# A change to a kernel

A Trainium2 kernel in Tile. Each change is traced through the code before it is run; then its result is given, and at the end why.

## The inputs

From the reference program:

~~~python
D_MODEL = 1024
BATCH = 1
SEQ = 1024
DEPTH = 2
DEC_BATCH = 8
DEC_SEQ = 1
PAST_LEN = 512
PAGE_SIZE = 128
N_MIXERS = 2
N_A_LAYERS = (DEPTH + 1) // 2
N_B_LAYERS = DEPTH // 2
CHUNK = 128
D_SGU = D_MODEL
SGU_GROUPS = 8
SGU_GROUP_DIM = D_SGU // SGU_GROUPS
N_HEADS = 8
HEAD_DIM = D_MODEL // N_HEADS
N_KV_HEADS = 2
KV_GROUP = N_HEADS // N_KV_HEADS
N_IDX_HEADS = 8
IDX_DIM = 64
TOPK_MAX = 256
Q_BLOCK = 128
Q_COLS = N_HEADS * HEAD_DIM
KV_COLS = N_KV_HEADS * HEAD_DIM
QI_COLS = N_IDX_HEADS * IDX_DIM
PROJ_B = Q_COLS + 2 * KV_COLS + QI_COLS + IDX_DIM + N_IDX_HEADS
D_FF = 2816
CONV_W = 3
ALPHA = (2 * DEPTH) ** 0.25
BETA = (8 * DEPTH) ** -0.25
LN_EPS = 1e-5
N_MOD = 6
kernel_name = 'hybrid_sgu_dsa_convglu_step'
~~~

The reference program's inputs, by name, type and shape:

~~~text
x_prompt: float32 [1, 1024, 1024]
x_sample: float32 [8, 1, 1024]
cache_k: float32 [1, 40, 128, 2, 128]
cache_v: float32 [1, 40, 128, 2, 128]
cache_kidx: float32 [1, 40, 128, 64]
state_conv: float32 [2, 8, 2, 2816]
page_table: int32 [8, 4]
c_prompt: float32 [1, 1024]
c_sample: float32 [8, 1024]
w_ada: float32 [2, 1024, 6144]
b_ada: float32 [2, 6144]
ln_g: float32 [2, 2, 1024]
ln_b: float32 [2, 2, 1024]
sgu_w_in: float32 [1, 1024, 2048]
sgu_b_in: float32 [1, 2048]
sgu_norm_g: float32 [1, 1024]
sgu_norm_b: float32 [1, 1024]
sgu_w_s: float32 [1, 8, 128, 128]
sgu_b_s: float32 [1, 8, 128]
sgu_w_out: float32 [1, 1024, 1024]
dsa_w_in: float32 [1, 1024, 2120]
dsa_w_out: float32 [1, 1024, 1024]
ffn_w_up: float32 [2, 1024, 5632]
ffn_conv_w: float32 [2, 3, 2816]
ffn_conv_b: float32 [2, 2816]
ffn_w_down: float32 [2, 2816, 1024]
~~~

## The kernel

This version passes the check below. Parts that the changes do not touch are left out, as marked.

~~~python
from collections import deque
from contextlib import ExitStack
import concourse.bass as bass
import concourse.tile as tile
from concourse import mybir
from concourse._compat import with_exitstack
F32 = mybir.dt.float32
F32R = mybir.dt.float32r
I32 = mybir.dt.int32
BF = mybir.dt.bfloat16
AF = mybir.ActivationFunctionType
OP = mybir.AluOpType
AX = mybir.AxisListType
D = 1024
KT = 8
NPT = 1024
NB = 8
T = NPT + NB
F = 2816
FT = 22
ALPHA = 4.0 ** 0.25
EPS = 1e-5
CH = [(0, 384), (384, 384), (768, 264)]
NEG = -1.0e30
BIG = 3.0e38
SCALE = 128 ** -0.5
KEEP_P = 256
KEEP_S = 128
NS = 513
SLOT = 1032
PUMP = (3, 4, 4)
PKV, PQ, PL = 7, 8, 2
PLAN = [("V1", "V", (2, 4)), ("A1", "A", (3, 5)), ("V2", "V", (7,)), ("A2", "A", (6, "s"))]
WV, WA = 2, 2
SPIN = [(1, 1), (3, 3), (2, 2), (1, 1)]
LAG = (3, 3, 3, 2, 2, 2, 2, 2)
U0 = 3
SAT = (6, 0)
QE = "GV"
KEEP = (3, 3)
SEVEN = (0, 1)
TH = 344
S0 = 4
DP = (0, 2, 2, 2, 3, 3, 3, 3, 3, 3, 0)
TB = (1, 4, 7)
# ... lines 46 to 52 left out
):
    nc = tc.nc
    V, A, G, PE, SP = nc.vector, nc.scalar, nc.gpsimd, nc.tensor, nc.sync
    big = ctx.enter_context(tc.tile_pool(name="big", bufs=1))
    rpool = ctx.enter_context(tc.tile_pool(name="rp", bufs=1))
    tp = ctx.enter_context(tc.tile_pool(name="tp", bufs=1))
    wp = ctx.enter_context(tc.tile_pool(name="wp", bufs=4))
    raws = ctx.enter_context(tc.tile_pool(name="raws", bufs=3))
    sm = ctx.enter_context(tc.tile_pool(name="sm", bufs=1))
    dram = ctx.enter_context(tc.tile_pool(name="dram", bufs=1, space=bass.MemoryType.DRAM))
    psum = ctx.enter_context(tc.tile_pool(name="psum", bufs=4, space=bass.MemoryType.PSUM))
    BUFS = {"T": 13, "P": 2, "E": 2}
    def Tt(name, dt=F32, tag="T", n=SLOT):
        return tp.tile([128, n], dt, name=name, tag=tag, bufs=BUFS[tag])
    def bank(tag="A"):
        return psum.tile([128, 512], F32, name="ps" + tag, tag="ps" + tag)
    pin = [False]
    def pinned(i):
        if pin[0]:
            tc.keep_in_program_order(i)
    def mm(out, l, r, start, stop):
        pinned(PE.matmul(out, l, r, start=start, stop=stop))
    def mm3(out, w, x, first, last):
        mm(out, w[0], x[0], first, False)
        mm(out, w[0], x[1], False, False)
        mm(out, w[1], x[0], False, last)
    def mm3m(out, w, x, first, last):
        mm(out, w[0], x[0], first, False)
        mm(out, w[1], x[0], False, False)
        mm(out, w[0], x[1], False, last)
    def f(ap):
        return ap.bitcast(F32)
    def split(hi, lo, src, e_hi, e_lo):
        if e_hi == "A":
            A.activation(hi, src, AF.Copy)
        elif e_hi == "G":
            G.tensor_scalar(hi, src, 1.0, 0.0, op0=OP.mult, op1=OP.add)
        else:
            V.tensor_copy(hi, src)
        (V if e_lo == "V" else G).tensor_tensor(lo, src, f(hi), op=OP.subtract)
    def load_w(src, cols, pool=None, eng="GG", raw=None):
        n = KT * cols
        raw = raws.tile([128, SLOT], F32, name="raw", tag="raw") if raw is None else raw
        SP.dma_start(raw[:, :n].rearrange("p (k c) -> p k c", k=KT), src.rearrange("(k p) c -> p k c", p=128))
        if pool:
            hi, lo = Tt("whi", F32R, pool), Tt("wlo", F32R, pool)
        else:
            hi = wp.tile([128, SLOT], F32R, name="whi", tag="W")
            lo = wp.tile([128, SLOT], F32R, name="wlo", tag="W")
        split(hi[:, :n], lo[:, :n], raw[:, :n], eng[0], eng[1])
        return (hi[:, :n].rearrange("p (k c) -> p k c", k=KT), lo[:, :n].rearrange("p (k c) -> p k c", k=KT))
    def load_rows(src, pool=None, eng="GG"):
        raw = raws.tile([128, SLOT], F32, name="raw", tag="raw")
        SP.dma_start(raw[:, :1024], src)
        if pool:
            hi, lo = Tt("whi", F32R, pool[0]), Tt("wlo", F32R, pool[1])
        else:
            hi = wp.tile([128, SLOT], F32R, name="whi", tag="W")
            lo = wp.tile([128, SLOT], F32R, name="wlo", tag="W")
        split(hi[:, :1024], lo[:, :1024], raw[:, :1024], eng[0], eng[1])
        return hi, lo
    Hh = big.tile([128, KT, T], F32R, name="Hh")
    Hl = big.tile([128, KT, T], F32R, name="Hl")
    def load_half(src, j, eng):
        raw = raws.tile([128, SLOT], F32, name="raw", tag="raw")
        SP.dma_start(raw[:, :512].rearrange("p (k c) -> p k c", k=4),
                     src[512 * j:512 * j + 512, :].rearrange("(k p) c -> p k c", p=128))
        w = wp.tile([128, SLOT], F32R, name="wh", tag="W")
        split(w[:, 0:512], w[:, 512:1024], raw[:, :512], eng[0], eng[1])
        return [w[:, 512 * i:512 * i + 512].rearrange("p (k c) -> p k c", k=4) for i in range(2)]
    fq = deque()
    def pump(n=1):
        for _ in range(n):
            if fq:
                fq.popleft()()
    def drain():
        while fq:
            fq.popleft()()
    def dense(w, cols, c, tag="A"):
        c0, n = CH[c]
        b = bank(tag)
        for k in range(KT):
            mm3(b[:cols, :n], (w[0][:, k, :cols], w[1][:, k, :cols]), (Hh[:, k, c0:c0 + n], Hl[:, k, c0:c0 + n]),
                k == 0, k == KT - 1)
        return b
    def dense_half(w, j, c, b):
        c0, n = CH[c]
        for k in range(4):
            mm3(b[:, :n], (w[0][:, k, :], w[1][:, k, :]), (Hh[:, 4 * j + k, c0:c0 + n], Hl[:, 4 * j + k, c0:c0 + n]),
                j == 0 and k == 0, j == 1 and k == 3)
    def blocks_of(c):
        return [[0, 1, 2], [3, 4, 5], [6, 7, 8]][c]
    def ntok(j):
        return 128 if j < 8 else 8
    ident = sm.tile([128, 128], F32, name="ident")
# ... lines 148 to 150 left out
    mhalf = sm.tile([128, 1], F32, name="mhalf")
    V.memset(mhalf, -0.5)
    def tr(out, in_):
        PE.transpose(out, in_, ident[:in_.shape[0], :in_.shape[0]])
# ... lines 155 to 158 left out
    SCT = sm.tile([128, KT, 32], F32, name="SCT", tag="x1")
# ... lines 160 to 164 left out
    MOD = [sm.tile([128, 48, 9], F32, name=f"MOD{l}") for l in range(2)]
# ... lines 166 to 172 left out
    for src in rows:
        starts.append(NPAR)
        NPAR += src.shape[0]
    pLNG, pLNB, pBADA, pSBI, pSNG, pSNB, pCW, pCB = starts
    PAR = sm.tile([128, NPAR], F32, name="PAR")
    PROW = Tt("prow", tag="E")
    def load_params():
        r = 0
        for src in rows:
            n, s = src.shape[0], 0
            while s < n:
                m = min(n - s, 128 - r % 128)
                i = r // 128
                A.dma_start(PROW[r % 128:r % 128 + m, i * 128:(i + 1) * 128], src[s:s + m, :])
                s += m
                r += m
    def turn_params():
        b = bank("B")
        for i in range((NPAR + 127) // 128):
            m = min(128, NPAR - i * 128)
            tr(b[:, i * 128:i * 128 + m], PROW[:m, i * 128:(i + 1) * 128])
        A.activation(PAR, b[:, :NPAR], AF.Copy)
    def ada_round(L, r, mk):
        st = {}
        def load(k):
            rw = [mk(), mk()]
            for half in range(2):
                SP.dma_start(rw[half][:, :1024],
                             w_ada[L, k * 128:(k + 1) * 128, 2048 * r + 1024 * half:2048 * r + 1024 * half + 1024])
            return rw
        def times(k, rw):
            if k == 0:
                st["b"] = bank("B")
            for g in range(4):
                pinned(PE.matmul(st["b"][32 * g:32 * g + 32, :512], SCT[:, k, :], rw[g // 2][:, (g % 2) * 512:(g % 2 + 1) * 512],
                                 start=(k == 0), stop=(k == KT - 1), skip_group_check=True))
        def step(k, later=False):
            rw = load(k)
            if later:
                return lambda: times(k, rw)
            times(k, rw)
        def fin():
            S = mk()
            A.activation(S[:, :512], st["b"], AF.Copy)
            b2 = bank("B")
            for j in range(4):
                tr(b2[:, j * 128:(j + 1) * 128], S[:, j * 128:(j + 1) * 128])
            bb = PAR[:, pBADA + L * 48 + 16 * r:pBADA + L * 48 + 16 * r + 16].rearrange("p (g j) -> p g j", j=4)
            mo = MOD[L][:, 16 * r:16 * r + 16, :].rearrange("p (g j) c -> p g j c", j=4)
            src = b2.rearrange("p (j g c) -> p g j c", j=4, g=4)
            for g in range(4):
                V.tensor_tensor(mo[:, g], src[:, g, :, 0:9], bb[:, g].unsqueeze(2).to_broadcast([128, 4, 9]), op=OP.add)
        out = [lambda later=False, k=k: step(k, later) for k in range(KT)]
        out.append(lambda later=False: fin())
        return out
    def rawmk():
        return raws.tile([128, SLOT], F32, name="raw", tag="raw")
    XT = {}
    def newR(name, dt=F32):
        return [rpool.tile([128, KT, CH[c][1]], dt, name=f"{name}{c}", tag=f"R{c}") for c in range(3)]
    R = newR("R")
    def fetch_x(c):
        for j in blocks_of(c):
            XT[j] = rawmk() if c == 0 else Tt("xt")
            SP.dma_start(XT[j][:ntok(j), :D],
                         x_prompt[0, j * 128:(j + 1) * 128, :] if j < 8 else x_sample.rearrange("b s d -> (b s) d"))
    def turn_x(c):
        for k in range(KT):
            b = bank("A")
            for i, j in enumerate(blocks_of(c)):
                tr(b[:, i * 128:i * 128 + ntok(j)], XT[j][:ntok(j), k * 128:(k + 1) * 128])
            if k % 2:
                V.tensor_copy(R[c][:, k, :], b[:, :CH[c][1]])
            else:
                A.activation(R[c][:, k, :], b[:, :CH[c][1]], AF.Copy)
    def half_load(k, hh):
        w = Tt("adaw", tag="P" if k in (2, 5) else "T")
        SP.dma_start(w[:, :1024].rearrange("p (s c) -> p s c", s=2),
                     w_ada[0, k * 128:(k + 1) * 128, :2048].rearrange("p (s c) -> p s c", s=2)[:, :, 512 * hh:512 * hh + 512])
        return w
    def half_step(k, w, b):
        for g in range(4):
            PE.matmul(b[32 * g:32 * g + 32, :256], SCT[:, k, :], w[:, 256 * g:256 * g + 256], start=(k == 0), stop=(k == KT - 1),
                      skip_group_check=True)
    def half_end(hh, b):
        S = Tt("adas")
        A.activation(S[:, :256], b[:, :256], AF.Copy)
        b2 = bank("B")
        for j in range(2):
            tr(b2[:, j * 128:(j + 1) * 128], S[:, j * 128:(j + 1) * 128])
        bb = PAR[:, pBADA:pBADA + 16].rearrange("p (s h g j) -> p h j s g", s=2, h=2, g=2)[:, hh]
        mo = MOD[0][:, 0:16, :].rearrange("p (s h g j) c -> p h j s g c", s=2, h=2, g=2)[:, hh]
        src = b2[:, :256].rearrange("p (j s g c) -> p j s g c", j=2, s=2, g=2)
        for j in range(2):
            for i in range(2):
                V.tensor_tensor(mo[:, j, i], src[:, j, i, :, 0:9], bb[:, j, i].unsqueeze(2).to_broadcast([128, 2, 9]), op=OP.add)
# ... lines 269 to 271 left out
    def zload(i):
        if i < 16:
            m = zorder[i]
            pieces[i] = load_w(win[:, m * 128:(m + 1) * 128], 128, eng="AV" if i < 2 else "GG")
        elif i < 24:
            dt = i - 16
            pieces[i] = load_w(sgu_w_out[0][:, dt * 128:(dt + 1) * 128], 128, pool=["T", "E", None, "T", "T", "T", "T", "T"][dt])
    def mod(L, i):
        return MOD[L][:, 8 * i:8 * i + 8, :]
    def gates(L, i, name):
        gp = sm.tile([128, KT], F32, name=name, tag="gp")
        gs = sm.tile([128, KT, NB], F32, name=name + "s", tag="gs")
        V.tensor_scalar(gp, mod(L, i)[:, :, 0], 1.0, None, op0=OP.add)
        V.tensor_scalar(gs, mod(L, i)[:, :, 1:9], 1.0, None, op0=OP.add)
        return gp, gs
    def affine(L, i, lnix):
        Gp = sm.tile([128, KT], F32, name="Gp", tag="Gp")
        Bp = sm.tile([128, KT], F32, name="Bp", tag="Bp")
        Gs = sm.tile([128, KT, NB], F32, name="Gs", tag="Gs")
        Bs = sm.tile([128, KT, NB], F32, name="Bs", tag="Bs")
        ga = sm.tile([128, KT], F32, name="ga", tag="ga")
        ba = sm.tile([128, KT], F32, name="ba", tag="ba")
# ... lines 294 to 310 left out
    def apply(c, k, b, af, R, lo="G"):
# ... lines 312 to 314 left out
        ht = sm.tile([128, 384], F32, name="ht", tag="ht", bufs=2)
# ... lines 316 to 324 left out
    def rstd_of(b0, b1, n):
        st = sm.tile([128, 2, 6], F32, name="st", tag="st", bufs=3)
        mv = sm.tile([128, 4], F32, name="mv", tag="mv", bufs=3)
        V.bn_stats(st[:n, 0, :], b0[:n, :512])
        V.bn_stats(st[:n, 1, :], b1[:n, :512])
        V.bn_aggr(mv[:n, 0:2], st[:n].rearrange("p a b -> p (a b)"))
        G.tensor_scalar(mv[:n, 1:2], mv[:n, 1:2], 1.0, EPS, op0=OP.mult, op1=OP.add)
        G.tensor_tensor(mv[:n, 2:3], mv[:n, 1:2], mhalf[:n], op=OP.pow)
        G.tensor_scalar(mv[:n, 3:4], mv[:n, 0:1], mv[:n, 2:3], -1.0, op0=OP.mult, op1=OP.mult)
        return mv[:n, 2:3], mv[:n, 3:4], mv[:n, 0:1]
    def turned(src, j, tag):
        bb = [bank(tag), bank(tag)]
        for k in range(KT):
            tr(bb[k // 4][:ntok(j), (k % 4) * 128:(k % 4 + 1) * 128], src(k))
        return bb
    def norm_block(src, j, nt, tag="B"):
        n = ntok(j)
        bb = turned(src, j, tag)
        rs, nm, _ = rstd_of(bb[0], bb[1], n)
        for i in range(2):
            A.activation(nt[:n, i * 512:(i + 1) * 512], bb[i][:n, :512], AF.Identity, scale=rs, bias=nm)
    def rblock(R, j):
        o = j * 128 - CH[j // 3][0]
        return lambda k: R[j // 3][:, k, o:o + ntok(j)]
    def ln_steps(R, c, af, after=None, tag="B", tags="EP"):
        st = {}
        def t1(j):
            st[j] = rawmk() if j % 3 == 2 else Tt("n", tag=tags[j % 3])
            norm_block(rblock(R, j), j, st[j], tag)
        def t2(k):
            b = bank(tag)
            for i, j in enumerate(blocks_of(c)):
                tr(b[:, i * 128:i * 128 + ntok(j)], st[j][:ntok(j), k * 128:(k + 1) * 128])
            apply(c, k, b, af, R)
        out = [lambda j=j: t1(j) for j in blocks_of(c)] + [lambda k=k: t2(k) for k in range(KT)]
        if after:
            out.append(after)
        return out
    load_params()
# ... lines 364 to 372 left out
    for k in range(KT):
        half_step(k, aw[0][k], b)
    aw.append([half_load(k, 1) for k in range(KT)])
    half_end(0, b)
    af0 = [sm.tile([128, KT] + ([NB] if i > 1 else []), F32, name=f"af0{i}", tag=t) for i, t in enumerate(("Gp", "Bp", "Gs", "Bs"))]
    def first_affine(hh):
        k = slice(4 * hh, 4 * hh + 4)
        V.tensor_scalar(af0[0][:, k], mod(0, 1)[:, k, 0], 1.0, None, op0=OP.add)
        V.tensor_copy(af0[1][:, k], mod(0, 0)[:, k, 0])
        V.tensor_scalar(af0[2][:, k], mod(0, 1)[:, k, 1:9], 1.0, None, op0=OP.add)
        V.tensor_copy(af0[3][:, k], mod(0, 0)[:, k, 1:9])
    def first_h(c, hh):
        for k in range(4 * hh, 4 * hh + 4):
            apply(c, k, R[c][:, k, :], (*af0, None, None), None, "GV"[k % 2])
# ... lines 387 to 392 left out
    C = Tt("C")
    wst = wsT[:, :1024].rearrange("p (g t) -> p g t", g=8)
    Cv = C[:, :1024].rearrange("p (g t) -> p g t", g=8)
    D8 = sm.tile([8, 8, 8], F32, name="D8", tag="x3")
    def sgu_consts():
# ... lines 398 to 407 left out
        ones = sm.tile([128, 128], F32, name="ones", tag="ht", bufs=2)
# ... lines 409 to 415 left out
        w00 = sm.tile([8, 8], F32, name="w00")
# ... lines 417 to 420 left out
    PSC = [sm.tile([128, FT, NB], F32, name=f"PSC{l}") for l in range(2)]
# ... lines 422 to 433 left out
        def cw(j):
            return PAR[:, pCW + (l * 3 + j) * FT:pCW + (l * 3 + j + 1) * FT].unsqueeze(2).to_broadcast([128, FT, NB])
# ... lines 436 to 442 left out
    VT = [Tt(f"V{m}") if m < 2 else None for m in range(8)]
    def sgu_v(i, c, b=None):
        b = dense(pieces[i], 128, c) if b is None else b
        c0, n = CH[c]
        if VT[i] is None:
            VT[i] = Tt(f"V{i}")
        A.activation(VT[i][:, c0:c0 + n], b[:, :n], AF.Gelu_apprx_tanh, bias=PAR[:, pSBI + 8 + i:pSBI + 9 + i])
        if i > 1:
            for k in ([i] if i < 6 else [i, i - 6]):
                G.tensor_scalar(R[c][:, k, :], R[c][:, k, :], ALPHA, 0.0, op0=OP.mult, op1=OP.add)
    zb = {(i, c): bank("B" if c == 2 else "A") for c in range(3) for i in range(2)}
    def z_half(i, c, hh):
        c0, n = CH[c]
        for k in range(4 * hh, 4 * hh + 4):
            mm3(zb[i, c][:, :n], (pieces[i][0][:, k, :], pieces[i][1][:, k, :]), (Hh[:, k, c0:c0 + n], Hl[:, k, c0:c0 + n]),
                k == 0, k == KT - 1)
# ... lines 459 to 476 left out
    conv_state(1)
    fq.extend(ada_round(0, 1, lambda: Tt("adaw", tag="P")))
    for i in range(2, 8):
        for c in range(3):
# ... lines 481 to 485 left out
    def mix(j, nt):
        n = ntok(j)
        for i in range(2):
            b = bank("B")
            for g in range(4):
                rhs = wst[:, 4 * i + g, :] if j < 8 else D8[:, 4 * i + g, :]
                mm(b[:, g * 128:g * 128 + n], nt[:n, (4 * i + g) * 128:(4 * i + g + 1) * 128], rhs, True, True)
            for g in range(4):
                m = 4 * i + g
                cc = Cv[:, m, :] if j < 8 else Cv[:, m, 0:1].to_broadcast([128, 8])
                V.scalar_tensor_tensor(VT[m][:, j * 128:j * 128 + n], b[:, g * 128:g * 128 + n],
                                       PAR[:, pSNG + m:pSNG + m + 1], cc, op0=OP.mult, op1=OP.add)
    NT = {}
    def vnorm(j):
        NT[j] = Tt("n", tag="E")
        norm_block(lambda k: VT[k][:, j * 128:j * 128 + ntok(j)], j, NT[j])
    def vmix(j):
        if j == 8:
            g0, g1 = rawmk(), rawmk()
            SP.dma_start(g0[:8, :D], bass.AP(tensor=sgu_norm_g.tensor, offset=sgu_norm_g.offset, ap=[[0, 8], [1, 1024]]))
            SP.dma_start(g1[:8, :D], bass.AP(tensor=sgu_norm_b.tensor, offset=sgu_norm_b.offset, ap=[[0, 8], [1, 1024]]))
            G.tensor_tensor(g0[:8, :D], NT[j][:8, :1024], g0[:8, :D], op=OP.mult)
            G.tensor_tensor(g0[:8, :D], g0[:8, :D], g1[:8, :D], op=OP.add)
            SP.dma_start(o_sgu[0, :, 0, :], g0[:8, :D])
        mix(j, NT[j])
    for j in range(9):
        if j < 8:
            fq.append(lambda j=j: vnorm(j) if j == 0 else None)
        fq.append(lambda j=j: (vnorm(j + 1) if j < 8 else None, vmix(j)))
    U = {}
    def product(m, c):
        c0, n = CH[c]
        V.tensor_tensor(VT[m][:, c0:c0 + n], VT[m][:, c0:c0 + n], U[m][:, c0:c0 + n], op=OP.mult)
# ... lines 519 to 545 left out
    def accumulate(R, dt, c, b, gate):
        gp, gs = gate
        c0, n = CH[c]
        npr = min(n, NPT - c0)
        V.scalar_tensor_tensor(R[c][:, dt, :npr], b[:, :npr], gp[:, dt:dt + 1], R[c][:, dt, :npr], op0=OP.mult, op1=OP.add)
        if n > npr:
            if dt == 0:
                t64[0] = sm.tile([128, KT, NB], F32, name="t64", tag="t64")
            V.tensor_tensor(t64[0][:, dt, :], b[:, npr:n], gs[:, dt, :], op=OP.mult)
            if dt == KT - 1:
                V.tensor_tensor(R[c][:, :, npr:n], R[c][:, :, npr:n], t64[0], op=OP.add)
    def out_proj(pcs, R, gate, af):
        for c in range(3):
            for dt in range(8):
                b = dense(pcs[dt], 128, c)
                accumulate(R, dt, c, b, gate)
                pump(2 if c else int(dt > 3))
            fq.extend(ln_steps(R, c, af, tags="PP" if c < 2 else "EP"))
    class Lazy:
        def __init__(self, *args):
            self.args, self.v = args, None
        def __iter__(self):
            if self.v is None:
                self.v = affine(*self.args)
            return iter(self.v)
    fq.extend(ada_round(0, 2, rawmk))
    out_proj([pieces[16 + d] for d in range(8)], R, gate, Lazy(0, 3, 0))
    def conv_glu(l, R, gate, tail_af, last, slow, prefetch=None):
# ... lines 574 to 576 left out
        def last_t(ff):
            return ff < FT - 1 or keep == 3
        def row_tags(ff):
            if not seven:
                return "TT" if last_t(ff) else None
            return "TT" if ff < 2 else ("PE" if ff == 2 else ("PT" if ff < FT - 2 else "TT"))
        wl = {}
        def wload(ff, s):
            if ff >= FT:
                return
            if s < 2:
                wl[ff, s] = load_w(up[:, s * F + ff * 128:s * F + (ff + 1) * 128], 128, pool="T" if ff == 1 else None)
            else:
                wl[ff, s] = load_rows(ffn_w_down[l, ff * 128:(ff + 1) * 128, :], pool=row_tags(ff), eng="AG" if seven and ff >= S0 else "GG")
        alast = sm.tile([128, 10, FT], F32, name="alast", tag="x2")
        gg = {}
        dq = deque()
        def down(grp, c, dt):
            c0, n = CH[c]
            b = bank("B")
            for i, ff in enumerate(grp):
                w = wl[ff, 2]
                mm3(b[:, :n], [x[:, dt * 128:(dt + 1) * 128] for x in w], [x[:, c0:c0 + n] for x in gg[ff]],
                    i == 0, i == len(grp) - 1)
            accumulate(R, dt, c, b, gate)
        def dpump(n):
            for _ in range(n):
                if dq:
                    dq.popleft()()
        tick = [0]
        def background():
            pump(2)
            tick[0] += 1
            if slow and not fq and tick[0] % (2 if seven else 4) == 0:
                slow.popleft()()
        class Tile:
            pass
        tiles = {}
        def parts(ff):
# ... lines 616 to 634 left out
            def up_part(c):
                c0, n = CH[c]
                b = dense(wl[ff, 1], 128, c)
                V.tensor_tensor(Cc[:, c0:c0 + n], b[:, :n], Cc[:, c0:c0 + n], op=OP.mult)
                split(gh[:, c0:c0 + n], gl[:, c0:c0 + n], Cc[:, c0:c0 + n], "A", "V")
            def finish():
                A.activation(alast[:, :, ff], As[:, 1022:1032], AF.Copy)
                if ff < FT - keep:
                    dq.extend(lambda c=c, dt=dt, ff=ff: down([ff], c, dt) for c in range(3) for dt in range(8))
            t.a, t.u, t.finish = gate_part, up_part, finish
        FB = {}
        def form(i, part, k):
            if (k, part) not in FB:
                FB[k, part] = Tt(f"F{k}{part}", F32R)
            return FB[k, part][:, i * TH:(i + 1) * TH]
        def form_steps():
            def X(i, j, k):
                return [f(x[:, 4 * i + k, j * TH:(j + 1) * TH]) for x in (Hh, Hl)]
            st = {}
            def sums(k):
                x11, x12, x21, x22 = (X(i, j, k) for i in range(2) for j in range(2))
                st[k] = rawmk()
                t1, t2, t4 = (st[k][:, i * TH:(i + 1) * TH] for i in range(3))
                V.tensor_tensor(t1, x12[0], x11[0], op=OP.subtract)
                V.tensor_tensor(t1, t1, x12[1], op=OP.add)
                V.tensor_tensor(t1, t1, x11[1], op=OP.subtract)
                G.tensor_tensor(t2, x22[0], t1, op=OP.subtract)
                G.tensor_tensor(t2, t2, x22[1], op=OP.add)
                G.tensor_tensor(t4, x21[0], t2, op=OP.subtract)
                G.tensor_tensor(t4, t4, x21[1], op=OP.add)
            def parts_of(k):
                form(0, 0, k), form(0, 1, k)
                split(FB[k, 0], FB[k, 1], st[k], "A", "V")
            def third(k):
                x12, x22 = X(0, 1, k), X(1, 1, k)
                d = sm.tile([128, 384], F32, name="d", tag="ht", bufs=2)[:, :TH]
                G.tensor_tensor(d, x22[0], x12[0], op=OP.subtract)
                G.tensor_tensor(d, d, x22[1], op=OP.add)
                G.tensor_tensor(d, d, x12[1], op=OP.subtract)
                split(Hh[:, k, TH:2 * TH], Hl[:, k, TH:2 * TH], d, "A", "V")
            return deque([lambda k=k, g=g: g(k) for k in range(4) for g in (sums, parts_of)] + [lambda k=k: third(k) for k in range(4)])
        raw_w, ops = {}, {}
        def wraw(ff, s):
            if ff < FT:
                t = raws.tile([128, SLOT], F32, name="raw", tag="raw")
                SP.dma_start(t[:, :1024].rearrange("p (k c) -> p k c", k=KT),
                             up[:, s * F + ff * 128:s * F + (ff + 1) * 128].rearrange("(k p) c -> p k c", p=128))
                raw_w[ff, s] = [t[:, 0:512], t[:, 512:1024]]
        def sums(ff, g):
            if ff >= FT:
                return
            (a11, a12), (a21, a22) = raw_w[ff, 0], raw_w[ff, 1]
            sf = Tt("sf", tag="P") if ff > S0 else rawmk()
            x, y = sf[:, 0:512], sf[:, 512:1024]
            if g == 1:
# ... lines 690 to 696 left out
        def operand(ff, name):
            if ff >= FT:
                return
            src = raw_w[ff, int(name[1]) - 1][int(name[2]) - 1] if name[0] == "A" else raw_w[ff, name]
            t = wp.tile([128, SLOT], F32R, name="ws", tag="W")
            hi, lo = t[:, 0:512], t[:, 512:1024]
            ops[ff, name] = [x.rearrange("p (k c) -> p k c", k=4) for x in (hi, lo)]
            split(hi, lo, src, "A", "G")
        def half_product(b, w, xs, first, last=True):
            for k in range(4):
                x = [x[k] for x in xs]
                for n, (i, j) in enumerate(((0, 0), (0, 1), (1, 0))):
                    pinned(PE.matmul(b[:, :TH], w[i][:, k, :], x[j], start=first and k == 0 and n == 0, stop=last and k == 3 and n == 2,
                                     skip_group_check=True))
        def seven_tile(ff):
            Cc, X = Tt("Cc", tag="E"), Tt("X", tag="E")
            As, p5 = X[:, 0:TH + 2], X[:, TH + 2:2 * TH + 2]
            u2 = sm.tile([128, 384], F32, name="u2", tag="ht", bufs=2)[:, :TH]
# ... lines 715 to 718 left out
            def x(i, j):
                return [[H[:, 4 * i + k, j * TH:(j + 1) * TH] for k in range(4)] for H in (Hh, Hl)]
            def t(i):
                return [[form(i, part, k) for k in range(4)] for part in range(2)]
            def W(name):
                return ops[ff, name]
            def conv(c0, n, src, at):
                for d, w in ((1, w1), (2, w0)):
                    o = max(0, d - at)
                    V.scalar_tensor_tensor(Cc[:, c0 + o:c0 + n], src[:, at + o - d:at + n - d], w, Cc[:, c0 + o:c0 + n],
                                           op0=OP.mult, op1=OP.add)
            def gelu(s):
                A.activation(Cc[:, s], Cc[:, s], AF.Gelu_apprx_tanh)
            def ends(s):
                split(gg[ff][0][:, s], gg[ff][1][:, s], Cc[:, s], "A", "V")
            def step(n):
                dpump(n)
# ... lines 736 to 808 left out
            if ff < FT - keep:
                dq.extend(lambda c=c, dt=dt, ff=ff: down([ff], c, dt) for c in range(3) for dt in range(8))
        for s in ((0, 0), (0, 1), (1, 0), (1, 1), (0, 2)):
            wload(*s)
# ... lines 813 to 815 left out
        for ff, p in seq:
# ... lines 817 to 823 left out
            if ff > 1 and forms:
                if len(forms) > 4 or (ff, p[0]) == (S0 - 1, "u") and p != "u0":
                    forms.popleft()()
                    if len(forms) < 4:
# ... lines 828 to 834 left out
            if p == "u2":
                if ff != 1:
                    if seven and n >= S0:
                        wraw(n, 1)
                    else:
                        wload(n, 1)
                if not seven or ff + 1 < S0:
                    wload(ff + 1, 2)
                tiles[ff].finish()
# ... lines 844 to 862 left out
        for c in range(3):
# ... lines 864 to 866 left out
            if tail_af:
                fq.extend(ln_steps(R, c, tail_af, (lambda c=c: last(c)) if last else None, "A", ("EE", "TT", "EE")[c]))
            else:
                last(c)
        def states():
            al = alast.rearrange("p t f -> p (t f)")
            b = bank("B")
            tr(b[:110, 0:128], al[:, 0:110])
            tr(b[:110, 128:256], al[:, 110:220])
            ao = Tt("ao")
            V.tensor_copy(ao[:110, :256], b[:110, :256])
            SP.dma_start(o_convp[l, 0].rearrange("j (f p) -> (j f) p", p=128), ao[0:44, 0:128])
            for s in range(NB):
                t = s + 2
                SP.dma_start(o_convs[l, s, 1].rearrange("(f p) -> f p", p=128),
                             ao[(t % 5) * 22:(t % 5) * 22 + 22, (t // 5) * 128:(t // 5 + 1) * 128])
        return states
    gate = gates(0, 5, "g05")
    slow = deque(x for r in range(3) for x in ada_round(1, r, rawmk))
    xsp = [dram.tile([128, KT, CH[c][1]], F32, name=f"xsp{c}") for c in range(3)]
    spilled = []
    def spill(c):
        SP.dma_start(xsp[c], R[c])
        spilled.append(c)
    dwin = dsa_w_in[0]
    dcols = [(2048, 72)] + [(1536 + 128 * i, 128) for i in range(4)] + [(1024 + 128 * i, 128) for i in range(4)] \
        + [(128 * i, 128) for i in range(8)]
    pcs = {}
    def dload(i):
        if i < len(dcols):
            o, n = dcols[i]
            pcs[i] = load_w(dwin[:, o:o + n], n, [None, None, "T", "T", "P"][i] if i < 5 else None, eng=QE if i >= 9 else "GG")
    states = conv_glu(0, R, gate, Lazy(1, 0, 1), spill, slow, lambda: (dload(0), dload(1), dload(2), dload(3)))
    misc = Tt("misc")
    at = [0]
    def carve(n, p=128):
        v = misc[:p, at[0]:at[0] + n]
        at[0] += n
        return v
# ... lines 906 to 908 left out
    QSI = sm.tile([64, 8, 32], F32, name="QSI", tag="x1")
    WI = WI.rearrange("p (b c) -> p b c", b=8)
# ... lines 911 to 933 left out
    pidx = sm.tile([128, 8], I32, name="pidx")
    iop = sm.tile([128, 1], F32, name="iop")
# ... lines 936 to 943 left out
    def gather(dst, src, s):
        G.indirect_dma_start(out=dst, out_offset=None, in_=src,
                             in_offset=bass.IndirectOffsetOnAxis(ap=pidx[:, s:s + 1], axis=0))
    KW = Tt("KW")
    KIh, KIl = Tt("KIh", F32R), Tt("KIl", F32R)
    def ki_part(c):
        b = dense(pcs[0], 72, c, "B")
        c0, n = CH[c]
        npr = min(n, NPT - c0)
        A.activation(KIh[0:64, c0:c0 + npr], b[0:64, :npr], AF.Copy)
        V.tensor_copy(KIh[64:128, c0:c0 + npr], b[0:64, :npr])
        V.tensor_tensor(KIl[0:64, c0:c0 + npr], b[0:64, :npr], f(KIh[0:64, c0:c0 + npr]), op=OP.subtract)
        G.tensor_scalar(KIl[64:128, c0:c0 + npr], f(KIl[0:64, c0:c0 + npr]), 1.0, 0.0, op0=OP.mult, op1=OP.add)
        A.activation(KW[0:72, c0:c0 + n], b[0:72, :n], AF.Copy)
    kiT = sm.tile([64, 8], F32, name="kiT")
    wisT = sm.tile([8, 8], F32, name="wisT")
    def ki_rows(c):
        jj = [j for j in blocks_of(c) if j < 8]
        m = len(jj)
        KWt = rawmk()[:, :m * 72].rearrange("p (a c) -> p a c", c=72)
        b = bank("A")
        for i, j in enumerate(jj):
            tr(b[:, i * 72:(i + 1) * 72], KW[0:72, j * 128:(j + 1) * 128])
        V.tensor_copy(KWt, b[:, :m * 72].rearrange("p (a c) -> p a c", c=72))
        SP.dma_start(o_kip[0, 0, jj[0] * 128:(jj[-1] + 1) * 128].rearrange("(a p) c -> p a c", p=128), KWt[:, :, 0:64])
        V.tensor_scalar(WI[:, jj[0]:jj[-1] + 1, :], KWt[:, :, 64:72], 8 ** -0.5, None, op0=OP.mult)
        if c == 2:
            V.tensor_copy(kiT, KW[0:64, NPT:T])
            b = bank("A")
            tr(b[:8, :72], KW[0:72, NPT:T])
            kis = rawmk()[:8, :64]
            V.tensor_copy(kis, b[:8, :64])
            SP.dma_start(o_kis[0, :, 0, :], kis)
            V.tensor_scalar(wisT, KW[64:72, NPT:T], 8 ** -0.5, None, op0=OP.mult)
    QI = newR("QI", F32R)
    V.memset(QSI, 0.0)
    def qi_part(t, c):
        b = dense(pcs[1 + t], 128, c, "B")
        c0, n = CH[c]
        npr = min(n, NPT - c0)
        h0, h1 = 2 * t, 2 * t + 1
        A.activation(QI[c][0:64, h0, :npr], b[0:64, :npr], AF.Copy)
        A.activation(QI[c][64:128, h1, :npr], b[64:128, :npr], AF.Copy)
        V.tensor_tensor(QI[c][64:128, h0, :npr], b[0:64, :npr], f(QI[c][0:64, h0, :npr]), op=OP.subtract)
        V.tensor_tensor(QI[c][0:64, h1, :npr], b[64:128, :npr], f(QI[c][64:128, h1, :npr]), op=OP.subtract)
        if n > npr:
            for e in range(2):
                for i in range(2):
                    V.tensor_copy(QSI[:, e::2, 8 * e + h0 + i], b[64 * i:64 * i + 64, npr + e:n:2])
    Spk = {}
    def S(b):
        if b not in Spk:
            Spk[b] = Tt(f"S{b}"), 0
            if b == 2:
                Spk[4] = Spk[2][0], 384
        t, o = Spk[b]
        return t[:, o:o + 128 * (b + 1)]
    def segs(w):
        return [(s, min(512, w - s)) for s in range(0, w, 512)]
    def idx_steps(b):
        def step(h, s, n):
            p = bank("A" if b < 6 else "B")
            q = QI[b // 3][:, h, (b % 3) * 128:(b % 3 + 1) * 128]
            mm(p[:, :n], q, KIh[:, s:s + n], True, False)
            mm(p[:, :n], q, KIl[:, s:s + n], False, True)
            rl = p if h % 2 else rawmk()
            A.activation(rl[:, :n], p[:, :n], AF.Relu, scale=0.125)
            if h == 0:
                V.tensor_scalar(S(b)[:, s:s + n], rl[:, :n], WI[:, b, h:h + 1], None, op0=OP.mult)
            else:
                V.scalar_tensor_tensor(S(b)[:, s:s + n], rl[:, :n], WI[:, b, h:h + 1], S(b)[:, s:s + n], op0=OP.mult, op1=OP.add)
        def diag():
            V.tensor_tensor(S(b)[:, b * 128:], S(b)[:, b * 128:], cmin, op=OP.min)
        return [lambda h=h, s=s, n=n: step(h, s, n) for h in range(8) for s, n in segs(128 * (b + 1))] + [diag]
    def search(name, items, eng):
        m = len(items)
        box = sm.tile([128, 9, m], F32, name="box" + name)
        cnt, acc, s, lim, sg = (box[:, i, :] for i in range(5))
        t, cand, bs, ng = (box[:, i, :].bitcast(I32) for i in range(5, 9))
        def bit(i):
            return bits[:, i:i + 1].to_broadcast([128, m])
        if eng == "V":
            def counts(c):
                for i, (_, x, n, W, K) in enumerate(items):
                    V.tensor_scalar(junkV[:n, :W], x, c if c == 0.0 else f(c[:n, i:i + 1]), 0.0, op0=OP.is_ge, op1=OP.add,
                                    accum_out=cnt[:n, i:i + 1])
            K = items[0][4]
            assert all(it[4] == K for it in items)
            t = cand
            tab = carve(31 * m) if m == 1 else sm.tile([128, 31 * m], F32, name="tab" + name, tag="x3")
            tab = tab.rearrange("p (i m) -> p i m", m=m)
            yield counts(0.0)
            V.tensor_scalar(s, cnt, K - 0.5, 2.0, op0=OP.is_ge, op1=OP.mult)
            V.tensor_scalar(s, s, -1.0, None, op0=OP.add)
            V.tensor_scalar(ng, cnt, K - 0.5, None, op0=OP.is_lt)
            V.tensor_scalar(cand, cnt, K - 0.5, -2147483648.0, op0=OP.is_lt, op1=OP.mult)
            V.tensor_tensor(cand, cand, bit(30), op=OP.bitwise_or)
            if m == 1:
                tab = tab[:, :, 0].bitcast(I32)
                V.tensor_scalar(bs, cnt, K - 0.5, -1.0, op0=OP.is_ge, op1=OP.mult)
                V.tensor_tensor(tab, bits, bs.to_broadcast([128, 31]), op=OP.bitwise_and)
                V.tensor_tensor(tab[:, 1:31], tab[:, 1:31], bits[:, 0:30], op=OP.bitwise_xor)
                for i in range(30, -1, -1):
                    yield counts(cand)
                    V.tensor_scalar(bs, cnt, K - 0.5, float(1 << i), op0=OP.is_gt, op1=OP.mult)
                    V.scalar_tensor_tensor(cand, bs, tab[:, i:i + 1], cand, op0=OP.bitwise_xor, op1=OP.bitwise_xor)
            else:
                V.tensor_scalar(acc, s, 2.0, None, op0=OP.add)
                V.tensor_tensor(tab, pows.unsqueeze(2).to_broadcast([128, 31, m]), acc.unsqueeze(1).to_broadcast([128, 31, m]),
                                op=OP.mult)
                V.tensor_scalar(tab[:, 0, :], tab[:, 0, :], -0.5, None, op0=OP.add)
                V.tensor_scalar(sg, s, 2.0, None, op0=OP.mult)
            for i in range(30, -1, -1) if m > 1 else ():
                yield counts(cand)
                V.scalar_tensor_tensor(acc, cnt, K - 0.5, sg, op0=OP.is_gt, op1=OP.mult)
                V.scalar_tensor_tensor(bs, acc, -0.5 * (1 << i), tab[:, i, :], op0=OP.mult, op1=OP.add)
                V.tensor_tensor(cand, cand, bs, op=OP.bitwise_xor)
            V.tensor_tensor(cand, cand, ng, op=OP.add)
        else:
            def counts(c, scale):
                for i, (_, x, n, W, K) in enumerate(items):
                    A.activation(junkA[:n, :W], x, AF.Sign, bias=c if c == 0.0 else f(c[:n, i:i + 1]),
                                 scale=scale if scale == -1.0 else scale[:n, i:i + 1], accum_out=cnt[:n, i:i + 1])
# ... lines 1067 to 1087 left out
        for i, (key, x, n, W, K) in enumerate(items):
            ci, ai, si, bi, ti = (v[:n, i:i + 1] for v in (cnt, acc, s, bs, t))
            while lock:
                yield
            lock.append(1)
            cum = Tt("cum", tag="E")
            if eng == "A":
# ... lines 1095 to 1109 left out
    def spin(nv, na):
        for e, n, width in (("V", nv, WV), ("A", na, WA)):
            for _ in range(n):
                for g in list(sq[e])[:width]:
                    if next(g, "end") == "end":
                        sq[e].remove(g)
    def ensure(key):
        while key not in done:
            spin(1, 1)
    def sample_scores():
        kc = [Tt("kc"), Tt("kc")]
        st = {}
        def load(h):
            for s in range(4 * h, 4 * h + 4):
                gather(kc[h][:, (s % 4) * 256:(s % 4 + 1) * 256], cki, s)
        def pair(ss):
            if not st:
                st["p"] = bank("A")
            kt = Tt("kt", tag="E")
            for i, s in enumerate(ss):
                b = bank("B")
                for r in range(4):
                    o = (s % 4) * 256 + r * 64
                    tr(b[0:64, r * 128:(r + 1) * 128], kc[s // 4][:, o:o + 64])
                A.activation(kt[0:64, i * 512:(i + 1) * 512].rearrange("d (p r) -> d r p", r=4),
                             b[0:64, :].rearrange("d (r p) -> d r p", r=4), AF.Copy)
            for i, s in enumerate(ss):
                r0, e = 32 * (s // 2), s % 2
                PE.matmul(st["p"][r0:r0 + 32, :512], QSI[:, s, :], kt[0:64, i * 512:(i + 1) * 512], start=(e == 0), stop=(e == 1),
                          skip_group_check=True)
        def end():
            SS = Spk[3][0][:, 512:1026]
            rl = rawmk()
            A.activation(rl[:, :512], st["p"], AF.Relu, scale=0.125)
            pn = bank("B")
            for s in range(NB):
                r0, e = 32 * (s // 2), s % 2
                PE.matmul(pn[r0:r0 + 32, :8], QSI[:, s, :], kiT, start=(e == 0), stop=(e == 1), skip_group_check=True)
            A.activation(rl[:, 512:520], pn[:, :8], AF.Relu, scale=0.125)
            b = bank("B")
            mm(b[:, :8], rep, wisT, True, True)
            V.tensor_tensor(WM, b[:, :8], rmask, op=OP.mult)
            b, b2 = bank("B"), bank("B")
            mm(b[:8, :512], WM, rl[:, :512], True, True)
            mm(b2[:8, :8], WM, rl[:, 512:520], True, True)
            V.tensor_copy(SS[:8, :512], b[:8, :512])
            V.tensor_tensor(t88, b2[:8, :8], ident[0:8, 0:8], op=OP.mult)
            V.tensor_reduce(SS[:8, 512:513], t88, axis=AX.X, op=OP.add)
            V.memset(SS[:8, 513:514], 0.0)
            starts("s")
        return [lambda: load(0), lambda: load(1)] + [lambda x=x: pair(x) for x in ((0, 2), (1, 3), (4, 6), (5, 7))] + [end]
    t88 = sm.tile([8, 8], F32, name="t88")
    ready = set()
    def starts(key):
        ready.add(key)
        for name, eng, keys in PLAN:
            if key in keys and ready.issuperset(keys):
                items = [(k, S(k), 128, 128 * (k + 1), KEEP_P) if k != "s" else (k, Spk[3][0][:8, 512:512 + NS], 8, NS, KEEP_S)
                         for k in keys]
                sq[eng].append(search(name, items, eng))
    for i in range(4, 5):
        dload(i)
    states()
    for c in range(3):
        while c not in spilled:
            pump()
        ki_part(c)
        pump(PUMP[c])
        for t in range(4):
            qi_part(t, c)
            if (t, c) == (0, 2):
                dload(5)
                dload(6)
            pump(PUMP[c])
            spin(*SPIN[0])
        fq.append(lambda c=c: ki_rows(c))
        for b in blocks_of(c):
            if 2 <= b < 8:
                fq.extend(idx_steps(b))
                fq.append(lambda b=b: starts(b))
    def turn_rmask():
        b = bank("B")
        tr(b[:8, 0:128], rmask)
        V.tensor_copy(ET, b[:8, 0:128])
    fq.append(turn_rmask)
    fq.extend(sample_scores())
    KTs = []
    VO = []
    knT = sm.tile([128, 2, 8], F32, name="knT")
    ksr, vsr = rawmk()[:8, :256], sm.tile([8, 256], F32, name="vsr", tag="x2")
    def kv_rows(kf, keep, srow, o_p, o_s):
        dst = []
        def go(i):
            if i % 2 == 0:
                dst.append(Tt("KO", tag="E") if keep is None else Tt("VO"))
                if keep is not None:
                    keep.append(dst[-1])
            b = bank("B")
            for j in range(2):
                for h in range(2):
                    tr(b[:, j * 256 + h * 128:j * 256 + (h + 1) * 128], kf[h][:, (2 * i + j) * 128:(2 * i + j + 1) * 128])
            A.activation(dst[i // 2][:, (i % 2) * 512:(i % 2 + 1) * 512], b, AF.Copy)
            if i % 2:
                SP.dma_start(o_p[0, 0, (i // 2) * 512:(i // 2 + 1) * 512].rearrange("(a p) h d -> p a (h d)", p=128),
                             dst[i // 2][:, :1024].rearrange("p (a c) -> p a c", a=4))
        def end():
            b = bank("B")
            for h in range(2):
                tr(b[:8, h * 128:(h + 1) * 128], kf[h][:, NPT:T])
            V.tensor_copy(srow, b[:8, :256])
            SP.dma_start(o_s[0, :, 0].rearrange("b h d -> b (h d)"), srow)
        return [lambda i=i: go(i) for i in range(4)] + [end]
    for w in range(2):
        kf = [Tt("kf0", tag="P"), Tt("kf1", tag="P")]
        for kvh in range(2):
            i = 5 + 2 * w + kvh
            if w == 0:
                kh, kl = Tt("kh", F32R), Tt("kl", F32R)
                KTs.append((kh, kl))
            for c in range(3):
                b = dense(pcs[i], 128, c)
                c0, n = CH[c]
                A.activation(kf[kvh][:, c0:c0 + n], b[:, :n], AF.Copy)
                if w == 0:
                    G.tensor_scalar(kh[:, c0:c0 + n], kf[kvh][:, c0:c0 + n], 1.0, 0.0, op0=OP.mult, op1=OP.add)
                    G.tensor_tensor(kl[:, c0:c0 + n], kf[kvh][:, c0:c0 + n], f(kh[:, c0:c0 + n]), op=OP.subtract)
                    if c == 2:
                        V.tensor_copy(knT[:, kvh, :], b[:, n - 8:n])
                pump(PKV)
                spin(*SPIN[1])
            dload(i + 2)
        if w == 0:
            fq.extendleft(reversed(kv_rows(kf, None, ksr, o_kp, o_ks)))
        else:
            fq.extend(kv_rows(kf, VO, vsr, o_vp, o_vs))
    def newQ(c):
        return rpool.tile([128, KT, CH[c][1]], F32, name=f"Q{c}", tag=f"R{c}")
    Q = [newQ(0)]
    def q_part(p, h, c, tag="A"):
        b = dense(pcs[p], 128, c, tag)
        A.activation(Q[c][:, h, :], b[:, :CH[c][1]], AF.Copy)
    for i in range(8):
        q_part(9 + i, i, 0)
# ... lines 1253 to 1260 left out
    def start_units(src, chunks, out, depth):
        seq = [(i, j) for i in range(8) for j in range(2)]
        wt, bk = {}, {}
        def load(n):
            if n < 16:
                i, j = seq[n]
                wt[n] = load_half(src[:, i * 128:(i + 1) * 128], j, QE)
        def unit(n):
            i, j = seq[n]
            for c in chunks:
                if j == 0:
                    bk[c] = bank("B")
                dense_half(wt[n], j, c, bk[c])
                if j == 1:
                    out(i, c, bk[c])
            load(n + depth)
        for n in range(depth):
            load(n)
        units.extend(lambda n=n: unit(n) for n in range(16))
    start_units(dwin, (1, 2), lambda h, c, b: A.activation(Q[c][:, h, :], b[:, :CH[c][1]], AF.Copy), 2)
    Lt, qq, oo = {}, {}, {}
    def mask(b):
        return m01[:, 128:256] if b == 0 else (m01 if b == 1 else S(b))
    def qk_head(b, h):
        W = 128 * (b + 1)
# ... lines 1286 to 1292 left out
        if W <= 384 and h % 4 < 2:
            L = sm.tile([128, 384], F32, name="L", tag="ht", bufs=2)
        else:
            L = wp.tile([128, SLOT], F32, name="L", tag="W")
        Lt[b, h] = L
        mx = sm.tile([128, 4], F32, name="mx", tag="mx", bufs=8)
# ... lines 1299 to 1307 left out
    def pv_head(b, h):
# ... lines 1309 to 1312 left out
        for k0 in range(0, b + 1, 4):
            kn = min(4, b + 1 - k0)
            p = bank("B")
            for kt in range(kn):
                tr(p[:, kt * 128:(kt + 1) * 128], Lt[b, h][:, (k0 + kt) * 128:(k0 + kt + 1) * 128])
            ph = rawmk()
            A.activation(ph[:, :kn * 128], p[:, :kn * 128], AF.Copy)
            for kt in range(kn):
# ... lines 1321 to 1328 left out
    def sample_attention():
        QSA = Tt("QSA")
# ... lines 1331 to 1337 left out
        L = QSA[:, 512:1025]
        KT2 = [Tt("kt")[:, :1024], Tt("kt")[:, :1024]]
        ms = sm.tile([128, 4], F32, name="ms")
        t8 = sm.tile([128, 8], F32, name="t8b")
        def keys(s):
            kc = Tt("kc", tag="E")
            gather(kc[:, :1024], ck, s)
            kt = st["kt", s] = KT2[s // 2 % 2]
            for v in range(2):
                b = bank("B")
                for r in range(4):
                    tr(b[:, r * 128:(r + 1) * 128], kc[:, r * 256 + v * 128:r * 256 + (v + 1) * 128])
                A.activation(kt[:, v * 512:(v + 1) * 512].rearrange("d (p r) -> d r p", r=4),
                             b.rearrange("d (r p) -> d r p", r=4), AF.Copy)
        def scores(ss):
            if "p" not in st:
                st["p"] = bank("A")
            for v in range(2):
                for s in ss:
                    r0, first = 32 * (s // 2), s % 2 == 0 and v == 0
                    PE.matmul(st["p"][r0:r0 + 32, :512], qsa[:, s, v, :], st["kt", s][:, v * 512:(v + 1) * 512], start=first, stop=False,
                              skip_group_check=True)
        def softmax():
            ensure("s")
            SS = Spk[3][0][:, 512:1026]
# ... lines 1363 to 1382 left out
        def transposed():
            b = bank("B")
            for r in range(4):
                tr(b[:, r * 128:(r + 1) * 128], L[:, r:512:4])
            st["PT"] = KT2[0]
            A.activation(st["PT"][:, :512], b, AF.Copy)
            V.tensor_scalar(t8, rmask, L[:, 512:513], None, op0=OP.mult)
            b = bank("B")
            tr(b[:8, :128], t8)
            V.tensor_copy(PN, b[:8, :128])
        def values(ss):
            if "o" not in st:
                st["o"] = bank("A")
            kc = {}
            for s in ss:
                kc[s] = Tt("kc", tag="TTEE"[s % 4])
                gather(kc[s][:, :1024], cv, s)
            def od(s):
                r0 = 32 * (s % 4)
                return st["o"][r0:r0 + 32, (s // 4) * 256:(s // 4 + 1) * 256]
            for r in range(4):
                for s in ss:
                    PE.matmul(od(s), st["PT"][:, r * 128 + 32 * (s // 2):r * 128 + 32 * (s // 2) + 32], kc[s][:, r * 256:(r + 1) * 256],
                              start=(r == 0), stop=False, skip_group_check=True)
            for s in ss:
                PE.matmul(od(s), PN[:, 32 * (s // 2):32 * (s // 2) + 32], vsr, start=False, stop=True, skip_group_check=True)
        def end():
            OS = KT2[1]
            V.tensor_copy(OS[:, :512], st["o"])
            b = bank("B")
            for i in range(4):
                tr(b[:, i * 128:(i + 1) * 128], OS[:, i * 128:(i + 1) * 128])
            for i in range(4):
                bh, v = divmod(i, 2)
                for e in range(2):
                    src = b[:, i * 128:(i + 1) * 128].rearrange("p (j r) -> p j r", j=4)[:, e::2, 8 * e + 4 * v:8 * e + 4 * v + 4]
                    V.tensor_copy(OS8[:, 4 * v:4 * v + 4, 4 * bh + e:4 * bh + e + 3:2], src.rearrange("p j g -> p g j"))
            split(Hh[:, :, NPT:T], Hl[:, :, NPT:T], OS8, "A", "V")
        out = []
        for x in ((0, 2), (1, 3), (4, 6), (5, 7)):
            out += [lambda s=x[0]: keys(s), lambda s=x[1]: keys(s), lambda x=x: scores(x)]
        out += [softmax, transposed]
        out += [lambda: values((0, 1, 2, 3))] + [lambda: None] * 2 + [lambda: values((4, 5, 6, 7))]
        return out + [end]
    R1 = {}
    def reload(c):
        R1[c] = rpool.tile([128, KT, CH[c][1]], F32, name=f"R1{c}", tag=f"R{c}")
        SP.dma_start(R1[c], xsp[c])
    gate12 = gates(1, 2, "g12")
    af13 = affine(1, 3, 2)
    def start_out(c):
        start_units(dwo, (c,), lambda dt, c, b: accumulate(R1, dt, c, b, gate12), 1)
        units.append(lambda: fq.extend(ln_steps(R1, c, af13, tags="EE")))
    heads = [(b, h) for b in range(8) for h in range(8)]
    late = deque()
    for i, (b, h) in enumerate(heads):
# ... lines 1439 to 1444 left out
        if (b, h) == SAT:
            fq.extend(sample_attention())
        qk_head(b, h)
        late.append((b, h))
        spin(*SPIN[3])
        s, e = ((0, 24), (27, 48), (51, 64))[i // 24]
# ... lines 1451 to 1473 left out
    R = [R1[c] for c in range(3)]
    fq.extend(ln_steps(R, 2, af13))
    gate = gates(1, 5, "g15")
    gbt = {}
    def final(c):
        if c == 0:
            for i, src in enumerate((ln_g, ln_b)):
                gbt[i] = raws.tile([128, SLOT], F32, name="raw", tag="raw")
# ... lines 1482 to 1497 left out
        for j in blocks_of(c):
            fq.append(lambda j=j: go(j))
    conv_glu(1, R, gate, None, final, None)()
    drain()
_INS = ['x_prompt', 'x_sample', 'cache_k', 'cache_v', 'cache_kidx', 'state_conv', 'page_table', 'c_prompt', 'c_sample',
        'w_ada', 'b_ada', 'ln_g', 'ln_b', 'sgu_w_in', 'sgu_b_in', 'sgu_norm_g', 'sgu_norm_b', 'sgu_w_s', 'sgu_b_s', 'sgu_w_out',
        'dsa_w_in', 'dsa_w_out', 'ffn_w_up', 'ffn_conv_w', 'ffn_conv_b', 'ffn_w_down']
_OUTS = [(1, 1024, 1024), (8, 1, 1024), (1, 1, 1024, 2, 128), (1, 1, 1024, 2, 128), (1, 1, 1024, 64), (1, 8, 1, 2, 128),
         (1, 8, 1, 2, 128), (1, 8, 1, 64), (1, 8, 1, 1024), (2, 1, 2, 2816), (2, 8, 2, 2816)]
def kernel(**inputs):
# ... lines 1508 to 1513 left out
    for name in _INS:
        a = _np.ascontiguousarray(inputs[name])
        arrays[f"in_{name}_dram"] = a
        args.append(nc.dram_tensor(f"in_{name}_dram", a.shape, mybir.dt.from_np(a.dtype), kind="ExternalInput").ap())
    for i, shape in enumerate(_OUTS):
        args.append(nc.dram_tensor(f"out_{i}_dram", shape, F32, kind="ExternalOutput").ap())
# ... lines 1520 to 1524 left out
~~~

## The check

Each version is built for the chip and then run in the instruction-level simulator with its race detector on. The run must end, and the outputs must be finite and agree with the reference within bounds. A version can fail by a data race, a semaphore race, a deadlock, NaN or inf, wrong values, a read of memory that it has not written, or a refusal by the build. The simulator fills memory that was never written with NaN and refuses most reads of bytes that still belong to an earlier tile. Tile gives a tile its slot at its first write; tiles of one tag take their slots in the order in which the code first writes them, while other ready work may be reordered; a deadlock over slots is found when the kernel is built.

## Change 1, to the kernel above

~~~diff
--- before.py
+++ after.py
@@ -1184,15 +1184,18 @@
             spin(*SPIN[0])
         fq.append(lambda c=c: ki_rows(c))
         for b in blocks_of(c):
-            if 2 <= b < 8:
+            if 2 <= b < 7:
                 fq.extend(idx_steps(b))
                 fq.append(lambda b=b: starts(b))
     def turn_rmask():
         b = bank("B")
         tr(b[:8, 0:128], rmask)
         V.tensor_copy(ET, b[:8, 0:128])
-    fq.append(turn_rmask)
-    fq.extend(sample_scores())
+    i7, ss = idx_steps(7), sample_scores()
+    fq.extend([turn_rmask] + ss[:2])
+    for i in range(4):
+        fq.extend(i7[4 * i:4 * i + 4] + ss[2 + i:3 + i])
+    fq.extend(i7[16:] + [lambda: starts(7)] + ss[6:])
     KTs = []
     VO = []
     knT = sm.tile([128, 2, 8], F32, name="knT")
~~~

### Trace

1. The hunk, line by line.
- `if 2 <= b < 7` removes block 7's steps and its `starts(7)` from the chunk loop.
- `i7, ss = idx_steps(7), sample_scores()` builds both lists.
- The new extends queue `turn_rmask` and `ss[:2]` (both gathers), then four groups of four i7 steps and one pair, then `i7[16:]`, `starts(7)` and `ss[6:]`.
- Touched: tag T (`kc`, `S7`), `psB`, `psA` (`st["p"]`), `raw` and tag E (`kt`).

2. Is any step lost? `segs(1024)` gives two segments. Eight heads make 16 steps, and `diag` is index 16. `ss` holds 2 loads, 4 pairs and `end`, 7 in all. The slices 0:4, 4:8, 8:12, 12:16 and 16: cover i7; `ss[2]` to `ss[5]` and `ss[6:]` cover the rest. `starts(7)` still follows `diag`, so nothing is dropped or repeated.

3. Does `end` still meet its inputs? `ki_rows(2)` is queued earlier and writes `kiT` and `wisT`; `turn_rmask` is still before `end`. `Spk[3]` is made by idx 3. This closes.

4. Does the longer life of `st["p"]` starve `psA`? `bank("A" if b < 6 else "B")` sends block 7 to `psB`. One of four A banks is held while each `dense` takes one and releases it after its copy. Three remain, so this closes.

5. Which T slots are live when the gathers run? First, the queue position. Before the c=1 pumps at most c2's leftover norm steps, `ki_rows(0)` and idx 2 (10) are queued. After them come 47 entries: `ki_rows(1)`, idx 3 (10), idx 4 (18), idx 5 (18). The c=2 pass pumps 5 × 4 = 20, so at most 20 of the 47 are gone: `ki_rows(1)`, idx 3 and 9 of idx 4. At the kv loop 27 remain, then `ki_rows(2)`, idx 6 (18), `turn_rmask` and the loads. The first load is therefore at least the 48th entry.

6. i=5 writes `kh`, `kl`, then pumps 21. i=6 writes the second `kh`, `kl`, after only 21 entries, and pumps 21 more. All four are written before any gather. `kv_rows` then goes to the front.

7. T tiles live at `load(1)`: `misc`; `KIh`, `KIl` (still read by idx 7); `S2` (shared with S4), `S3`, `S5`, `S6`; `kh`, `kl` twice. That is 1 + 2 + 4 + 4 = 11. `KW` has its last printed reader in `ki_rows(2)`, so it is not counted. The T weights of `dload(2)` and `dload(3)` ended with qi. The two `kc` make 13, and `BUFS = {"T": 13, ...}`. All slots are taken.

8. `i7[0]` then first writes `S7` through `V.tensor_scalar(S(b)[:, s:s + n], rl...)`. It is a fourteenth tile. In the old order S7 was twelfth, and idx 7's end released `KIh`/`KIl` before the gathers needed slots.

9. Can a slot come free first? The S tiles remain as masks in `mask(b)`, and `kh`/`kl` remain in `KTs`. `KIh`/`KIl` need all of idx 7. `misc` holds the carved constants. That leaves `kc[0]`, last read by pair (1,3), which is queued after `i7[0:8]`.

10. Can pair (1,3) overtake the stalled Vector work? Its banks are `psB`, first written in code order after those of i7[0] to i7[7]. i7[0], i7[1] copy into two `raw` tiles, which stay held since V cannot read them into S7. i7[2], i7[3] have odd h: `rl = p if h % 2`, so two B banks stay held. Pair (0,2) can pass through the other two. i7[4] takes the third `raw` at best; i7[5] needs a fourth of `bufs=3`, so its bank stays held. i7[6] takes the fourth bank, and i7[7] gets none. Pair (1,3) cannot transpose, so `kc[0]` is not released.

11. The cycle: S7 waits for `kc[0]`; `kc[0]` waits for pair (1,3); that pair waits for B banks; those wait for Vector ops on S7. The Trainium skill describes Vector as a strict FIFO, which offers no escape. Reordering does not break the first-write order of one tag.

12. Other places: `kt` in tag E is written and read within one pair step. The left-out parts of `search` could hold E or T tiles; more T tiles would only tighten the count. No illegal operand appears.

13. Ranking: the T shortage is met at slot allocation in the build, before any simulated value. The forecast is a deadlock, resting on 11 + 2 + 1 against 13 slots.

Verdict before the run: it deadlocks (chance of passing: 6 in 100).

### Result

The version deadlocked.

~~~text
DeadlockException: Deadlock detected!
Tile g15_18107 (needed by I-18109, InstTensorScalarPtr from kernel.py::284) is waiting for a slot of tag 'gp' of pool 'sm' (bufs=1); all of that tag's slots are held by g12_14316.
Tile g15s_18108 (needed by I-18110, InstTensorScalarPtr from kernel.py::285) is waiting for a slot of tag 'gs' of pool 'sm' (bufs=1); all of that tag's slots are held by g12s_14317.
Tile kc_12584 (needed by I-13285, InstDMACopy from kernel.py::945) is waiting for a slot of tag 'T' of pool 'tp' (bufs=13); all of that tag's slots are held by KIh_11770, KIl_11771, S2_12148, S3_12348, S5_12692, S6_12962, junk_11757, kc_12583, kh_12590, kh_12824, kl_12591, kl_12825, misc_11734.
Tile raw_13402 (needed by I-13403, InstActivation from kernel.py::1010) is waiting for a slot of tag 'raw' (without tag= or offset=, a tile's tag is its name) of pool 'raws' (bufs=3); all of that tag's slots are held by raw_13298, raw_13305, raw_13396.
Tile psB_13410 (needed by I-13411, InstMatmult from kernel.py::74) is waiting for a slot of tag 'psB' (without tag= or offset=, a tile's tag is its name) of pool 'psum' (bufs=4); all of that tag's slots are held by psB_13367, psB_13372, psB_13399, psB_13405.
If the tiles on a line above must be live at the same time, raise bufs= for their tag or give some of them another tag.
  line 1523, in kernel: with _tile.TileContext(nc, schedule_with_timeline_sim=True) as tc:
~~~

## Trying a fix

Steps 7 to 11 found the cycle. The message adds `junk_11757`, so `kc_12584` itself is the fourteenth T tile, with S7 queued behind it. A repair must give both `kc` storage outside T; tag R0 is idle between QI[0]'s use by idx 2 and Q[0].

~~~diff
--- before.py
+++ after.py
@@ -1118,5 +1118,6 @@
             spin(1, 1)
     def sample_scores():
-        kc = [Tt("kc"), Tt("kc")]
+        kr = rpool.tile([128, 2048], F32, name="kcr", tag="R0")
+        kc = [kr[:, 0:1024], kr[:, 1024:2048]]
         st = {}
         def load(h):
~~~

T now peaks at twelve tiles plus S7, exactly 13, so idx 7 and the pairs can interleave. The 2048 columns fit R0's 3072. The queue holds about 77 entries, `kv_rows` included, against 84 pumps, so the gathers are first written before Q[0] and the pairs finish before it too. The remaining risk lies in left-out code of `search`, whose `cum` shares tag E with `kt`, and in `st["p"]` holding one psA bank longer. Chance of passing: 84 in 100.

The patched version passed the check.

The pass confirms that moving both `kc` buffers out of T clears the deadlock, and that the risks named for `cum` and `st["p"]` did not stop this run; the patched version was not run on a chip. The patch cures the fault and keeps the whole interleaving. It gives up some freedom in R0: `Q[0]` must now wait for the last reads of the gathers. The forecast said that a repair must give both `kc` storage outside T. That is too strict: the old order, with block 7's steps ahead of the gathers, also makes the room with both `kc` in T, as the version before the change shows.

## Why change 1 failed

Rule, from the checker's statement: a tile takes its slot at its first write, and one tag's tiles are first written in code order. A tile that waits for a slot therefore also holds back every later tile of its tag.

Before the change, block 7's steps came ahead of the gathers. S7 took the thirteenth slot, and the end of block 7 released KIh and KIl, two slots for the two gathers.

After the change, `kc_12583` takes the thirteenth slot and `kc_12584` waits, with S7 behind it. KIh and KIl are released only by the end of block 7, which needs S7. `kc_12583` is released only by pair (1,3), whose psB banks are held by block 7's steps that wait for S7.

On a chip. The build stops while the instructions are being ordered, so no program exists and nothing reaches a chip.

The trace in hindsight. Steps 9 and 10 decided it, and step 10's account of `raw` and psB matches the message.

Step 7, "11" and "The two `kc` make 13": with junk there are 12, and the two gathers make 14. junk is created in left-out lines, which the step did not flag; step 12 allowed for more T tiles only in general.

Step 8, "It is a fourteenth tile": S7 is the fifteenth. "In the old order S7 was twelfth": it was thirteenth.

Step 11, "S7 waits for `kc[0]`": the release of kc[0] would go to kc_12584 first, and S7 would still wait behind it.

Step 13, "11 + 2 + 1 against 13 slots": the sum is 12 + 2 + 1.

The failing result settles that no hidden release freed a slot.

To carry over. When a change moves the first writes of new tiles ahead of the last reads of tiles sharing their tag, count that tag's live tiles at each first write. Then check whether the reader that frees a slot is queued behind work needing the waiting tile or a later tile of the tag.
